# A change to a kernel

A Trainium2 kernel in Tile. Each change is traced through the code before it is run; then its result is given, and at the end why.

## The reference

~~~python
import jax, jax.numpy as jnp
from jax import lax
import numpy as np
D_MODEL = 2048
BATCH = 1
SEQ = 512
DEPTH = 1
D_HGRN = D_MODEL // 2
HGRN_HEAD_DIM = 128
HGRN_HEADS = D_HGRN // HGRN_HEAD_DIM
D_CONV = D_MODEL - D_HGRN
D_MIX = D_HGRN + D_CONV
CONV_WIDTH = 3
CHUNK = 64
D_FF = -(-8 * D_MODEL // (3 * 256)) * 256
EPS = 1e-6
SPLIT_SIZES = (D_HGRN, D_HGRN, D_HGRN, D_HGRN, D_HGRN, D_CONV, D_CONV, D_CONV)
D_IN_PROJ = sum(SPLIT_SIZES)
SPLIT_OFFSETS = [int(o) for o in np.cumsum(SPLIT_SIZES)[:-1]]
kernel_name = "bidir_hgrn2_shortconv_hybrid"
def _rmsnorm(x, w):
    x32 = x.astype(jnp.float32)
    y = x32 * lax.rsqrt(jnp.mean(x32 * x32, axis=-1, keepdims=True) + EPS)
    return (y * w.astype(jnp.float32)).astype(x.dtype)
def _lower_bounds(lb_param):
    c = jnp.cumsum(jax.nn.softmax(lb_param.astype(jnp.float32), axis=0), axis=0)
    return c - c[0:1]
def _chunk_recurrence(q, k, v, log_f):
    bsz, s, h, dk = q.shape
    dv = v.shape[-1]
    n = s // CHUNK
    def to_chunks(t):
        return t.reshape(bsz, n, CHUNK, h, t.shape[-1]).transpose(1, 0, 3, 2, 4)
    mask = jnp.tril(jnp.ones((CHUNK, CHUNK), dtype=bool))[:, :, None]
    def step(state, inp):
        qi, ki, vi, gi = inp
        b = jnp.cumsum(gi, axis=-2)
        o_inter = jnp.einsum('bhck,bhkv->bhcv', qi * jnp.exp(b), state)
        diff = b[..., :, None, :] - b[..., None, :, :]
        decay = jnp.exp(jnp.where(mask, diff, -jnp.inf))
        scores = jnp.einsum('bhtk,bhsk,bhtsk->bhts', qi, ki, decay)
        o_intra = jnp.einsum('bhts,bhsv->bhtv', scores, vi)
        b_last = b[..., -1:, :]
        new_state = state * jnp.exp(b_last)[..., 0, :, None] + jnp.einsum(
            'bhck,bhcv->bhkv', ki * jnp.exp(b_last - b), vi)
        return new_state, o_inter + o_intra
    state0 = jnp.zeros((bsz, h, dk, dv), jnp.float32)
    _, o = lax.scan(step, state0, (to_chunks(q), to_chunks(k), to_chunks(v), to_chunks(log_f)))
    return o.transpose(1, 0, 3, 2, 4).reshape(bsz, s, h, dv)
def _hgrn2_mixer(q_pre, fz_fwd, fz_bwd, i_pre, gate, lb_f, lb_b, norm_w):
    bsz, s, _ = q_pre.shape
    def heads(t):
        return t.reshape(bsz, s, HGRN_HEADS, HGRN_HEAD_DIM).astype(jnp.float32)
    q = jax.nn.silu(heads(q_pre))
    v = heads(i_pre)
    def gates(fz, lb):
        lb = lb.reshape(HGRN_HEADS, HGRN_HEAD_DIM)
        log_f = jnp.logaddexp(jnp.log(lb), jnp.log1p(-lb) + jax.nn.log_sigmoid(heads(fz)))
        return -jnp.expm1(log_f), log_f
    k_f, g_f = gates(fz_fwd, lb_f)
    k_b, g_b = gates(fz_bwd, lb_b)
    o_fwd = _chunk_recurrence(q, k_f, v, g_f)
    flip = lambda t: jnp.flip(t, axis=1)
    o_bwd = flip(_chunk_recurrence(flip(q), flip(k_b), flip(v), flip(g_b)))
    o = _rmsnorm(o_fwd + o_bwd, norm_w.reshape(HGRN_HEADS, HGRN_HEAD_DIM))
    o = o.reshape(bsz, s, D_HGRN) * jax.nn.silu(gate.astype(jnp.float32))
    return o.astype(q_pre.dtype)
def _short_conv_mixer(b_gate, c_gate, h, conv_w):
    u = c_gate * h
    rhs = conv_w[:, None, :].astype(u.dtype)
    y = lax.conv_general_dilated(u, rhs, window_strides=(1,), padding=((1, 1),),
                                 dimension_numbers=('NWC', 'WIO', 'NWC'),
                                 feature_group_count=D_CONV)
    return b_gate * y
def setup_inputs(seed: int = 0) -> dict:
    key = jax.random.key(seed)
    ks = jax.random.split(key, 12)
    f32 = jnp.float32
    nrm = lambda k, shape, fan_in: jax.random.normal(k, shape, f32) * (fan_in ** -0.5)
    return {
        "x": jax.random.normal(ks[0], (BATCH, SEQ, D_MODEL), f32),
        "attn_norm_w": 1.0 + 0.02 * jax.random.normal(ks[1], (DEPTH, D_MODEL), f32),
        "w_in": nrm(ks[2], (DEPTH, D_MODEL, D_IN_PROJ), D_MODEL),
        "lb_fwd": 0.1 * jax.random.normal(ks[3], (DEPTH, D_HGRN), f32),
        "lb_bwd": 0.1 * jax.random.normal(ks[4], (DEPTH, D_HGRN), f32),
        "hgrn_norm_w": 1.0 + 0.02 * jax.random.normal(ks[5], (DEPTH, D_HGRN), f32),
        "conv_w": nrm(ks[6], (DEPTH, CONV_WIDTH, D_CONV), CONV_WIDTH),
        "w_out": nrm(ks[7], (DEPTH, D_MIX, D_MODEL), D_MIX),
        "ffn_norm_w": 1.0 + 0.02 * jax.random.normal(ks[8], (DEPTH, D_MODEL), f32),
        "w_gate_up": nrm(ks[9], (DEPTH, D_MODEL, 2 * D_FF), D_MODEL),
        "w_down": nrm(ks[10], (DEPTH, D_FF, D_MODEL), D_FF),
        "final_norm_w": 1.0 + 0.02 * jax.random.normal(ks[11], (D_MODEL,), f32),
    }
def reference(x, attn_norm_w, w_in, lb_fwd, lb_bwd, hgrn_norm_w, conv_w, w_out,
              ffn_norm_w, w_gate_up, w_down, final_norm_w):
    lbs_f = _lower_bounds(lb_fwd)
    lbs_b = _lower_bounds(lb_bwd)
    for l in range(DEPTH):
        h = _rmsnorm(x, attn_norm_w[l])
        proj = jnp.einsum('bsd,de->bse', h, w_in[l])
        q_pre, fz_f, fz_b, i_pre, gate, b_gate, c_gate, h_conv = jnp.split(proj, SPLIT_OFFSETS, axis=-1)
        y_rec = _hgrn2_mixer(q_pre, fz_f, fz_b, i_pre, gate, lbs_f[l], lbs_b[l], hgrn_norm_w[l])
        y_conv = _short_conv_mixer(b_gate, c_gate, h_conv, conv_w[l])
        mixed = jnp.concatenate([y_rec, y_conv], axis=-1)
        x = x + jnp.einsum('bse,ed->bsd', mixed, w_out[l])
        h2 = _rmsnorm(x, ffn_norm_w[l])
        g, u = jnp.split(jnp.einsum('bsd,df->bsf', h2, w_gate_up[l]), 2, axis=-1)
        x = x + jnp.einsum('bsf,fd->bsd', jax.nn.silu(g) * u, w_down[l])
    return _rmsnorm(x, final_norm_w)
_drawn_inputs = setup_inputs
def setup_inputs(seed=0):
    import zlib
    import numpy as np
    out = dict(_drawn_inputs(seed))
    spreads = {}
    factors = {'hgrn_norm_w': 7.588, 'ffn_norm_w': 4.744, 'final_norm_w': 2.903}
    for name, (base, spread) in spreads.items():
        noise = np.random.default_rng([zlib.crc32(name.encode()), seed]).standard_normal(out[name].shape)
        drawn = base * np.exp(spread * noise) if base else spread * noise
        out[name] = __import__('jax').numpy.asarray(drawn.astype(out[name].dtype))
    for name, factor in factors.items():
        out[name] = (out[name] * factor).astype(out[name].dtype)
    return out
~~~

## The kernel

This version passes the check below.

~~~python
import math
from contextlib import ExitStack
import concourse.bass as bass
import concourse.tile as tile
from concourse import mybir
F32 = mybir.dt.float32
F32R = mybir.dt.float32r
I32 = mybir.dt.int32
AF = mybir.ActivationFunctionType
ALU = mybir.AluOpType
PSUM = bass.MemoryType.PSUM
DRAM = bass.MemoryType.DRAM
P = 128
T = 512
DM = 2048
KT = DM // P
NH = 8
NCV = 8
DFF = 5632
FT = DFF // P
EPS = 1e-6
KBLOCKS = [16, 16, 12]
H = T // 2
QW = 8 * P
PRE = 10
RAWB, HLB = 4, 5
SPN, TPN, HPN = 39, 8, 18
C_ATT, C_LBF, C_LBB, C_HN, C_CV, C_FFN, C_FIN = 0, 16, 24, 32, 40, 64, 80
NSM = 96
def vap(t, off, dims):
    a = t[:]
    return bass.AP(a.tensor, a.offset + off, [list(a.ap[0])] + [list(d) for d in dims])
class K:
    def __init__(self, ctx, tc):
        self.tc, self.nc, self.ctx = tc, tc.nc, ctx
        self.n = 0
        self.const = self.pool(ctx, "const", 1)
        self.wp = self.pool(ctx, "wp", 3)
        self.dp = self.pool(ctx, "dp", 1, DRAM)
    def pool(self, ctx, name, bufs, space=None, **kw):
        if space is not None:
            kw["space"] = space
        return ctx.enter_context(self.tc.tile_pool(name=name, bufs=bufs, **kw))
    def nm(self, s):
        self.n += 1
        return f"{s}_{self.n}"
    def slot(self, dt=F32, pool=None):
        return (pool or self.tp).tile([P, T], dt, tag="s", name=self.nm("s"))
    def bank(self, tag):
        return self.ps.tile([P, T], F32, tag=tag, name=self.nm(tag), bufs=self.banks[tag])
    def constants(self, small):
        nc = self.nc
        c = self.const
        self.mhalf = c.tile([P, 4], F32, name="mhalf")
        nc.vector.memset(self.mhalf, -0.5)
        warm = c.tile([P, 4], F32, name="warm")
        nc.scalar.activation(warm, self.mhalf, AF.Sigmoid)
        self.sm = c.tile([P, NSM], F32, name="sm")
        nc.scalar.dma_start(out=self.sm, in_=small)
        self.ones = c.tile([P, P], F32, name="ones")
        nc.gpsimd.memset(self.ones, 1.0)
        self.ident = c.tile([P, P], F32, name="ident")
        self.block_diag(self.ident, 1)
    def block_diag(self, e, B):
        nc = self.nc
        n = P // B
        nc.gpsimd.affine_select(e, self.ones, [[-B, n], [0, B]], ALU.is_ge, 0.0, 0, 1)
        nc.gpsimd.affine_select(e, e, [[B, n], [0, B]], ALU.is_ge, 0.0, B - 1, -1)
    def rec_constants(self, pool):
        nc = self.nc
        self.masks = []
        prev = self.ident
        for lb in range(7):
            if lb < 6:
                e = pool.tile([P, P], F32, tag="eq", name=f"eq{lb}", bufs=2)
                self.block_diag(e, 2 << lb)
            else:
                e = self.ones
            m = pool.tile([P, P], I32, name=f"mask{lb}")
            nc.vector.tensor_tensor(out=m, in0=e, in1=prev, op=ALU.subtract)
            self.masks.append(m)
            prev = e
        d = pool.tile([P, 16], F32, name="lb_d")
        lb = self.sm[:, C_LBF:C_LBF + 16]
        nc.vector.tensor_tensor(out=d, in0=lb, in1=lb, op=ALU.subtract)
        base = pool.tile([P, 16], F32, name="lb_base")
        nc.vector.memset(base, math.e)
        ex = pool.tile([P, 16], F32, name="lb_e")
        nc.gpsimd.tensor_tensor(out=ex, in0=base, in1=d, op=ALU.pow)
        rs = pool.tile([P, 16], F32, name="lb_r")
        nc.vector.reciprocal(out=rs, in_=ex)
        nc.vector.tensor_tensor(out=ex, in0=ex, in1=rs, op=ALU.mult)
        self.lb = pool.tile([P, 16], F32, name="lb")
        nc.vector.tensor_tensor(out=self.lb, in0=ex, in1=ex, op=ALU.subtract)
        self.omlb = pool.tile([P, 16], F32, name="omlb")
        nc.vector.tensor_scalar(out=self.omlb, in0=self.lb, scalar1=-1.0, scalar2=1.0,
                                op0=ALU.mult, op1=ALU.add)
    def sub(self, out, a, b):
        self.nc.vector.tensor_tensor(out=out, in0=a, in1=b, op=ALU.subtract)
    def add(self, out, a, b):
        self.nc.vector.tensor_tensor(out=out, in0=a, in1=b, op=ALU.add)
    def mul(self, out, a, b):
        self.nc.vector.tensor_tensor(out=out, in0=a, in1=b, op=ALU.mult)
    def split(self, hi, lo, src):
        self.nc.scalar.copy(hi, src)
        self.sub(lo, src, hi.bitcast(F32))
    def split_scaled(self, hi, lo, src, w):
        self.nc.scalar.activation(hi, src, AF.Copy, scale=w)
        self.nc.vector.scalar_tensor_tensor(out=lo, in0=src, scalar=w, in1=hi.bitcast(F32),
                                            op0=ALU.mult, op1=ALU.subtract)
    def hl(self, src, w=None, pool=None):
        pool = pool or self.sp
        hi, lo = self.slot(F32R, pool), self.slot(F32R, pool)
        if w is None:
            self.split(hi, lo, src)
        else:
            self.split_scaled(hi, lo, src, w)
        return hi, lo
    def load(self, dram, n=DM, pieces=1):
        raw = self.wp.tile([P, DM], F32, tag="raw", name=self.nm("raw"), bufs=RAWB)
        c = n // pieces
        for i in range(pieces):
            s = slice(i * c, (i + 1) * c)
            self.nc.sync.dma_start(out=raw[:, s], in_=dram[:, s])
        return raw
    def wsplit(self, src, n=QW, pieces=1):
        hi = self.wp.tile([P, QW], F32R, tag="hi", name=self.nm("hi"), bufs=HLB)
        lo = self.wp.tile([P, QW], F32R, tag="lo", name=self.nm("lo"), bufs=HLB)
        c = n // pieces
        for i in range(pieces):
            s = slice(i * c, (i + 1) * c)
            self.split(hi[:, s], lo[:, s], src[:, s])
        return hi, lo
    def weights(self, dram, n=DM, pieces=1):
        raw = self.load(dram, n, pieces)
        p = max(1, pieces * QW // n)
        return [self.wsplit(raw[:, c:min(c + QW, n)], min(QW, n - c), p) for c in range(0, n, QW)]
    def mm3(self, out, ahi, alo, bhi, blo, start, stop, **kw):
        mm = self.nc.tensor.matmul
        mm(out, ahi, bhi, start=start, stop=False, **kw)
        mm(out, ahi, blo, start=False, stop=False, **kw)
        mm(out, alo, bhi, start=False, stop=stop, **kw)
    def gemm(self, ws, act, t0=0, tn=T, tick=None):
        ps = self.bank("g")
        n = len(act)
        for k in range(n):
            hi, lo = ws[k // 8]
            s = slice((k % 8) * P, (k % 8 + 1) * P)
            ah, al = act[k]
            self.mm3(ps[:, :tn], hi[:, s], lo[:, s], ah[:, t0:t0 + tn], al[:, t0:t0 + tn],
                     k == 0, k == n - 1)
            if tick and k in (3, 7, 11, 15):
                tick()
        return ps
    def rstd(self, sq, n, tn=T):
        for r in self.rstd_steps(sq, n, tn):
            pass
        return r
    def rstd_steps(self, sq, n, tn=T):
        nc = self.nc
        g = tn // P
        ps = self.bank("m")
        for i in range(g):
            nc.tensor.matmul(ps[:, i:i + 1], sq[:, i * P:(i + 1) * P], self.ones[:, 0:1],
                             start=True, stop=True)
        ms = self.const.tile([P, 4], F32, tag="rs_ms", name=self.nm("ms"), bufs=2)
        nc.vector.tensor_scalar(out=ms[:, :g], in0=ps[:, :g], scalar1=1.0 / n, scalar2=EPS,
                                op0=ALU.mult, op1=ALU.add)
        rc = self.const.tile([P, 4], F32, tag="rs_rc", name=self.nm("rc"), bufs=2)
        nc.gpsimd.tensor_tensor(out=rc[:, :g], in0=ms[:, :g], in1=self.mhalf[:, :g], op=ALU.pow)
        diag = self.slot()
        nc.vector.tensor_tensor(
            out=vap(diag, 0, [[P, g], [1, P]]), in0=vap(self.ident, 0, [[0, g], [1, P]]),
            in1=vap(rc, 0, [[1, g], [0, P]]), op=ALU.mult)
        yield
        pb = self.bank("m")
        nc.tensor.matmul(pb[:, :tn], self.ones, diag[:, :tn], start=True, stop=True)
        yield rc, pb
    def stationary(self, Kt, B):
        kc = self.slot()
        self.nc.scalar.copy(vap(kc, 0, [[2 * B, T // (2 * B)], [B, 2], [1, B]]),
                            vap(Kt, 0, [[2 * B, T // (2 * B)], [T + B, 2], [1, B]]))
        return kc
    def recurrence(self, q, Kt, T1, V, res):
        nc = self.nc
        rp = self.rp
        Qt = rp.tile([P, 2, T], F32, tag="Q", name=self.nm("Q"))
        self.mul(Qt[:, 0, :], q, T1[:, 1, :])
        self.mul(Qt[:, 1, :], q, T1[:, 0, :])
        A = rp.tile([P, 4, T], F32, tag="A", name=self.nm("A"))
        kd = self.slot()
        self.add(kd, Kt[:, 0, :], Kt[:, 1, :])
        self.mul(kd, kd, q)
        kc = self.stationary(Kt, 1)
        yield
        yield
        dc = self.bank("m")
        for g in range(4):
            nc.tensor.matmul(dc[:, g:g + 1], kd[:, g * P:(g + 1) * P], self.ones[:, 0:1],
                             start=True, stop=True)
        Ad = vap(A, 0, [[T + P, 4], [1, P]])
        self.mul(Ad, vap(self.ident, 0, [[0, 4], [1, P]]), vap(dc, 0, [[1, 4], [0, P]]))
        Tl, n = T1, T
        for lb in range(9):
            B = 1 << lb
            if B < P:
                ps = self.bank("r")
                for g in range(4):
                    dims = [[2 * B, P // (2 * B)], [T + B, 2], [1, B]]
                    nc.tensor.matmul(ps[:, g * P:(g + 1) * P], kc[:, g * P:(g + 1) * P],
                                     vap(Qt, g * P, dims), start=True, stop=True)
            elif B == P:
                ps = self.bank("r")
                for g in range(4):
                    d = g % 2
                    t = g ^ 1
                    nc.tensor.matmul(ps[:, g * P:(g + 1) * P], Kt[:, d, g * P:(g + 1) * P],
                                     Qt[:, 1 - d, t * P:(t + 1) * P], start=True, stop=True)
            else:
                for d in range(2):
                    ps = self.bank("r")
                    tq = 256 * (1 - d)
                    for j in range(2):
                        s = 2 * d + j
                        nc.tensor.matmul(ps[:, j * 256:(j + 1) * 256],
                                         Kt[:, d, s * P:(s + 1) * P],
                                         Qt[:, 1 - d, tq:tq + 256], start=True, stop=True)
                    nc.scalar.copy(A[:, 2 * d:2 * d + 2, tq:tq + 256],
                                   vap(ps, 0, [[256, 2], [1, 256]]))
                break
            np_ = T // (2 * B)
            kap = vap(Kt, 0, [[T + B, 2], [2 * B, np_], [1, B]])
            self.mul(kap, kap, vap(Tl, 1, [[n - 1, 2], [2, np_], [0, B]]))
            if 2 * B < P:
                kc = self.stationary(Kt, 2 * B)
            qb = vap(Qt, 0, [[2 * B, np_], [1, B]])
            self.mul(qb, qb, vap(Tl, n + 1, [[2, np_], [0, B]]))
            qf = vap(Qt, T + B, [[2 * B, np_], [1, B]])
            self.mul(qf, qf, vap(Tl, 0, [[2, np_], [0, B]]))
            if B < P:
                Tn = rp.tile([P, 2, n // 2], F32, tag=f"T{n // 2}", name=self.nm("T"))
                self.mul(Tn, vap(Tl, 0, [[n, 2], [2, n // 2]]), vap(Tl, 1, [[n, 2], [2, n // 2]]))
                Tl, n = Tn, n // 2
                nc.vector.copy_predicated(Ad, vap(self.masks[lb], 0, [[0, 4], [1, P]]),
                                          vap(ps, 0, [[P, 4], [1, P]]))
            else:
                nc.scalar.copy(vap(A, P, [[1280, 2], [384, 2], [1, P]]),
                               vap(ps, 0, [[256, 2], [128, 2], [1, P]]))
            yield
        yield "free"
        po = self.bank("r")
        for s in range(4):
            nc.tensor.matmul(po, V[s], A[:, s, :], start=(s == 0), stop=(s == 3))
        res.append(po)
def body(tc, xT, small, wi, wp, wo, wg, wd, out):
    with ExitStack() as ctx:
        k = K(ctx, tc)
        k.constants(small)
        k.sp = k.pool(ctx, "sp", SPN)
        k.tp = k.pool(ctx, "tp", TPN)
        k.ps = k.pool(ctx, "ps", 1, PSUM)
        k.banks = {"g": 4, "r": 3, "m": 1}
        x1d = k.dp.tile([KT, P, T], F32, name="x1d")
        pre = k.dp.tile([PRE, P, T], F32, name="pre")
        xnd = k.dp.tile([KT, P, H], F32, name="xnd")
        md = k.dp.tile([KT, P, T], F32, name="md")
        hd = k.dp.tile([FT, P, T], F32, name="hd")
        with tc.manual_schedule(engines={mybir.EngineType.PE}):
            mhl = mixer(k, ctx, xT, wi, wp, md)
        xn, forms = out_proj(k, xT, mhl, wo, x1d, xnd, pre, wg)
        with tc.manual_schedule(engines={mybir.EngineType.PE}):
            gate_up(k, forms, pre, wg, hd)
        down(k, hd, x1d, wd, out)
def mixer(k, ctx, xT, wi, wp, md):
    nc = k.nc
    rctx = ExitStack()
    k.rp = k.pool(rctx, "rp", 1)
    k.rec_constants(k.rp)
    sm = k.sm
    col = lambda i: sm[:, i:i + 1]
    hT = []
    raw = [k.wp.tile([P, DM], F32, tag="raw", name=k.nm("raw"), bufs=RAWB) for _ in range(2)]
    w0 = []
    for kt in range(KT):
        xs = k.slot()
        nc.sync.dma_start(out=xs, in_=xT[kt])
        if kt % 2 == 0:
            j = kt // 2
            s = slice((j % 4) * T, (j % 4 + 1) * T)
            nc.sync.dma_start(out=raw[j // 4][:, s], in_=wi[0, j // 4, :, s])
        hT.append(k.hl(xs, col(C_ATT + kt)))
        if kt % 2 == 0:
            if kt % 4 == 0:
                w0.append([k.wp.tile([P, QW], F32R, tag=t, name=k.nm(t), bufs=HLB) for t in ("hi", "lo")])
            d = slice((j % 2) * T, (j % 2 + 1) * T)
            k.split(w0[-1][0][:, d], w0[-1][1][:, d], raw[j // 4][:, s])
    pending = []
    free = []
    def tick():
        if pending:
            got = next(pending[0], "end")
            if got == "end":
                pending.pop(0)
            free.append(got)
    def values_mm(w, first):
        if first:
            pss = [k.bank(t) for t in "rrrg"]
            order = [(kt, t) for kt in range(KT) for t in range(4)]
        else:
            two = [k.bank("g") for _ in range(2)]
            pss = [two[t // 2] for t in range(4)]
            order = [(kt, t) for t in range(4) for kt in range(KT)]
        outs = [pss[t][:, o:o + 256] for t in range(4) for o in [0 if first else (t % 2) * 256]]
        for i, (kt, t) in enumerate(order):
            hi, lo = w[kt // 4]
            e = slice((kt % 4) * 256, (kt % 4 + 1) * 256)
            s = slice(t * P, (t + 1) * P)
            k.mm3(outs[t], hT[kt][0][:, s], hT[kt][1][:, s], hi[:, e], lo[:, e],
                  kt == 0, kt == KT - 1)
            if i % 8 == 7:
                tick()
        return outs
    def values(pss):
        vs = []
        for t in range(4):
            v = k.rp.tile([P, 256], F32, tag="v", name=k.nm("v"), bufs=8)
            nc.scalar.activation(v, pss[t], AF.Copy, scale=rk[:, t:t + 1])
            vs.append(v)
        return vs
    def proj_mm(i):
        return k.gemm(k.weights(wp[i]), hT, tick=tick)
    def evac(ps, pool=None):
        z = k.slot(pool=pool)
        k.mul(z, ps, R)
        return z
    def proj(i, pool=None):
        return evac(proj_mm(i), pool)
    psv = values_mm(w0, True)
    ps0 = [proj_mm(0)]
    ssum = k.slot(pool=k.sp)
    for kt in range(KT):
        xs = k.slot()
        nc.sync.dma_start(out=xs, in_=xT[kt])
        if kt == 0:
            nc.scalar.activation(ssum, xs, AF.Square)
        else:
            nc.scalar.activation(xs, xs, AF.Square)
            k.add(ssum, ssum, xs)
    ps0.append(proj_mm(1))
    rcol, rps = k.rstd(ssum, DM)
    R = k.slot(pool=k.sp)
    nc.scalar.copy(R, rps)
    rk = k.rp.tile([P, 4], F32, name="rk")
    nc.vector.tensor_copy(out=rk, in_=rcol)
    V = values(psv)
    mixed = {}
    mhl = []
    def again(i):
        if i in mixed:
            m = mixed[i]
        else:
            m = k.slot()
            nc.sync.dma_start(out=m, in_=md[i])
        return k.hl(m, pool=k.hp if i < 9 else None)
    def keep(i, m):
        if i >= KT - 2:
            mixed[i] = m
        else:
            nc.sync.dma_start(out=md[i], in_=m)
    def head_rest(h, q, Kt, T1, vs, get_gt):
        res = []
        yield from k.recurrence(q, Kt, T1, vs, res)
        o = k.slot()
        nc.scalar.copy(o, res[0])
        sq = k.slot()
        nc.scalar.activation(sq, o, AF.Square)
        yield
        for r in k.rstd_steps(sq, P):
            if r is None:
                yield
        k.mul(o, o, r[1])
        nc.vector.scalar_tensor_tensor(out=o, in0=o, scalar=col(C_HN + h), in1=get_gt[0],
                                       op0=ALU.mult, op1=ALU.mult)
        keep(h, o)
    for h in range(NH):
        hh = (h % 2) * P
        vs = [v[:, hh:hh + P] for v in V]
        q = evac(ps0[0], k.sp) if h == 0 else proj(4 * h, k.sp)
        s = k.slot()
        nc.scalar.activation(s, q, AF.Sigmoid)
        k.mul(q, q, s)
        z0 = evac(ps0[1]) if h == 0 else proj(4 * h + 1)
        if h:
            while "free" not in free:
                tick()
        free.clear()
        Kt = k.rp.tile([P, 2, T], F32, tag="K", name=k.nm("K"))
        T1 = k.rp.tile([P, 2, T], F32, tag="T512", name=k.nm("T1"))
        for d in range(2):
            z = z0 if d == 0 else proj(4 * h + 2)
            c = d * 8 + h
            nc.scalar.activation(T1[:, d, :], z, AF.Sigmoid)
            nc.scalar.activation(Kt[:, d, :], z, AF.Sigmoid, scale=-1.0)
            nc.vector.tensor_scalar(out=T1[:, d, :], in0=T1[:, d, :],
                                    scalar1=k.omlb[:, c:c + 1], scalar2=k.lb[:, c:c + 1],
                                    op0=ALU.mult, op1=ALU.add)
            nc.vector.tensor_scalar_mul(out=Kt[:, d, :], in0=Kt[:, d, :],
                                        scalar1=k.omlb[:, c:c + 1])
        gt = []
        pending.append(head_rest(h, q, Kt, T1, vs, gt))
        if len(pending) == 1:
            tick()
        g = proj(4 * h + 3, k.sp)
        s = k.slot()
        nc.scalar.activation(s, g, AF.Sigmoid)
        k.mul(g, g, s)
        gt.append(g)
        if h % 2 == 1 and h < NH - 1:
            w = [x for j in range(2) for x in k.weights(wi[(h + 1) // 2, j])]
            V = values(values_mm(w, False))
    for j in range(NCV):
        b = proj(32 + 3 * j)
        cg = proj(32 + 3 * j + 1)
        hc = proj(32 + 3 * j + 2)
        u = k.const.tile([P, T + 2], F32, tag="u", name=k.nm("u"), bufs=1)
        nc.vector.memset(u[:, 0:1], 0.0)
        nc.vector.memset(u[:, T + 1:T + 2], 0.0)
        k.mul(u[:, 1:T + 1], cg, hc)
        w = [col(C_CV + 3 * j + i) for i in range(3)]
        y = k.slot(pool=k.sp if 8 + j >= KT - 2 else None)
        nc.vector.tensor_scalar_mul(out=y, in0=u[:, 0:T], scalar1=w[0])
        for i in (1, 2):
            nc.vector.scalar_tensor_tensor(out=y, in0=u[:, i:T + i], scalar=w[i], in1=y,
                                           op0=ALU.mult, op1=ALU.add)
        k.mul(y, y, b)
        keep(8 + j, y)
        if j == 1:
            while pending:
                tick()
            rctx.close()
            k.hp = k.pool(ctx, "hp", HPN, reuse_waits="tile")
        if j >= 1:
            while len(mhl) < min(9, 2 * j):
                mhl.append(again(len(mhl)))
    while len(mhl) < KT:
        mhl.append(again(len(mhl)))
    return mhl
def norm_rows(k, ssum):
    _, pb = k.rstd(ssum, DM, H)
    R = k.slot()
    k.nc.scalar.copy(R[:, :H], pb[:, :H])
    return R[:, :H]
def out_proj(k, xT, mhl, wo, x1d, xnd, pre, wg):
    nc = k.nc
    xn = []
    F = {}
    def form(name, j, src, pool=None):
        f = k.slot(F32R, pool or k.sp)
        k.split(f[:, :H], f[:, H:], src)
        F[name, j] = (f[:, :H], f[:, H:])
    def scale(h, kt):
        x = xn[h][kt]
        nc.vector.scalar_tensor_tensor(out=x, in0=x, scalar=k.sm[:, C_FFN + kt:C_FFN + kt + 1],
                                       in1=R, op0=ALU.mult, op1=ALU.mult)
        return x
    def first(f):
        t = first_products(k, F, wg, f)
        nc.sync.dma_start(out=pre[f], in_=t)
    order = [j + 8 * i for j in range(8) for i in range(2)]
    for h in range(2):
        ts = slice(h * H, (h + 1) * H)
        pairs = [k.slot(pool=k.sp) for _ in range(8)]
        xn.append([pairs[kt % 8][:, (kt // 8) * H:(kt // 8 + 1) * H] for kt in range(KT)])
        sums = ssum if h else None
        ssum = k.slot()[:, :H]
        for e in range(KT):
            ws = k.weights(wo[e])
            xs = k.slot()[:, :H]
            nc.sync.dma_start(out=xs, in_=xT[e, :, ts])
            ps = k.gemm(ws, mhl, h * H, H)
            x1 = xn[h][e]
            k.add(x1, ps[:, :H], xs)
            nc.sync.dma_start(out=x1d[e, :, ts], in_=x1)
            if e == 0:
                nc.scalar.activation(ssum, x1, AF.Square)
            else:
                sq = k.slot()[:, :H]
                nc.scalar.activation(sq, x1, AF.Square)
                k.add(ssum, ssum, sq)
            if h and e == 0:
                steps = k.rstd_steps(sums, DM, H)
                next(steps)
            if h and e == 1:
                _, pb = next(steps)
                R = k.slot()[:, :H]
                nc.scalar.copy(R, pb[:, :H])
            if h and 2 <= e < 10:
                for kt in order[2 * e - 4:2 * e - 2]:
                    x = scale(0, kt)
                    nc.sync.dma_start(out=xnd[kt], in_=x)
                    form(("b11", "b21")[kt // 8], kt % 8, x)
    for f in range(3):
        first(f)
    steps = k.rstd_steps(ssum, DM, H)
    next(steps)
    _, pb = next(steps)
    R = k.slot()[:, :H]
    nc.scalar.copy(R, pb[:, :H])
    for j in range(8):
        if 3 + j < PRE:
            first(3 + j)
        tmp = k.slot()
        t1, t2 = tmp[:, :H], tmp[:, H:]
        old = k.slot()
        b12, b22 = scale(1, j), scale(1, 8 + j)
        b11, b21 = old[:, :H], old[:, H:]
        nc.sync.dma_start(out=b11, in_=xnd[j])
        nc.sync.dma_start(out=b21, in_=xnd[8 + j])
        pl = k.hp if j < 3 else None
        p3 = k.hp if j < 4 else None
        k.sub(t1, b12, b11)
        form("t1", j, t1, p3)
        k.sub(t2, b22, t1)
        form("t2", j, t2, p3)
        form("b22", j, b22, p3)
        k.sub(b12, b22, b12)
        form("t3", j, b12, pl)
        k.sub(b21, b21, t2)
        form("t4", j, b21, pl)
    return xn, F
def product(k, ps, w, F, name, start, stop):
    for j in range(8):
        s = slice(j * P, (j + 1) * P)
        bh, bl = F[name, j]
        k.mm3(ps[:, :H], w[0][:, s], w[1][:, s], bh, bl, start and j == 0, stop and j == 7,
              skip_group_check=True)
def first_products(k, F, wg, f):
    raw = k.load(wg[f])
    keep = k.slot()
    a = k.bank("r")
    for i, name in enumerate(("b11", "b21")):
        product(k, a, k.wsplit(raw[:, i * QW:(i + 1) * QW]), F, name, i == 0, i == 1)
        k.nc.scalar.copy(keep[:, i * H:(i + 1) * H], a[:, :H])
    return keep
def gate_up(k, F, pre, wg, hd):
    nc = k.nc
    for f in range(FT):
        r1 = k.load(wg[f])
        r2 = k.load(wg[FT + f])
        a11, a12, a21, a22 = r1[:, :QW], r1[:, QW:], r2[:, :QW], r2[:, QW:]
        g = k.slot()
        v = k.slot()
        c5, c22 = v[:, :H], v[:, H:]
        b, d = k.bank("g"), k.bank("g")
        early = f < PRE
        if early:
            c1 = k.slot()[:, :H]
            nc.sync.dma_start(out=c1, in_=pre[f, :, :H])
            nc.sync.dma_start(out=g[:, :H], in_=pre[f, :, H:])
        else:
            w = k.wsplit(a11)
            product(k, b, w, F, "b11", True, False)
            nc.scalar.copy(g[:, :H], b[:, :H])
        S = a21
        k.add(S, a21, a22)
        w = k.wsplit(S)
        product(k, d, w, F, "t1", True, False)
        nc.scalar.copy(c5, d[:, :H])
        k.sub(S, S, a11)
        w = k.wsplit(S)
        product(k, b, w, F, "t2", early, False)
        if early:
            k.add(g[:, H:], c1, b[:, :H])
        else:
            nc.scalar.copy(g[:, H:], b[:, :H])
            a = k.bank("r")
            w = k.wsplit(a12)
            product(k, a, w, F, "b21", True, True)
            k.add(g[:, :H], g[:, :H], a[:, :H])
        k.sub(a12, a12, S)
        k.sub(S, a22, S)
        w = k.wsplit(S)
        product(k, b, w, F, "t3", False, False)
        if early:
            k.add(c22, c1, b[:, :H])
        else:
            nc.scalar.copy(c22, b[:, :H])
        w = k.wsplit(a12)
        product(k, d, w, F, "b22", False, True)
        k.add(g[:, H:], g[:, H:], d[:, :H])
        w = k.wsplit(a22)
        product(k, b, w, F, "t4", False, True)
        s = k.slot()
        nc.scalar.activation(s, g, AF.Sigmoid)
        k.mul(g, g, s)
        k.add(v[:, H:], c22, c5)
        k.mul(g[:, H:], g[:, H:], v[:, H:])
        if early:
            k.add(c5, c1, b[:, :H])
            k.mul(g[:, :H], g[:, :H], c5)
        else:
            k.mul(g[:, :H], g[:, :H], b[:, :H])
        nc.sync.dma_start(out=hd[f], in_=g)
def down(k, hd, x1d, wd, out):
    nc = k.nc
    acc = []
    f0 = 0
    for nb in KBLOCKS:
        hid = []
        for i in range(nb):
            t = k.slot()
            nc.sync.dma_start(out=t, in_=hd[f0 + i])
            hid.append(k.hl(t, pool=k.hp if i < 9 else None))
        w = [wd[d, :, f0 * P:(f0 + nb) * P] for d in range(KT)]
        if f0 + nb == FT:
            for h in range(2):
                last(k, w, nb, hid, acc, out, h)
        else:
            for d in range(KT):
                if f0 == 0:
                    t = k.slot(pool=k.sp)
                    nc.sync.dma_start(out=t, in_=x1d[d])
                    acc.append(t)
                ps = k.gemm(k.weights(w[d], nb * P), hid)
                k.add(acc[d], acc[d], ps)
        f0 += nb
def last(k, w, nb, hid, acc, out, h):
    nc = k.nc
    ts = slice(h * H, (h + 1) * H)
    ssum = k.slot()[:, :H]
    for d in range(KT):
        ps = k.gemm(k.weights(w[d], nb * P), hid, h * H, H)
        a = acc[d][:, ts]
        k.add(a, a, ps[:, :H])
        if d == 0:
            nc.scalar.activation(ssum, a, AF.Square)
        else:
            sq = k.slot()[:, :H]
            nc.scalar.activation(sq, a, AF.Square)
            k.add(ssum, ssum, sq)
        nc.scalar.activation(a, a, AF.Copy, scale=k.sm[:, C_FIN + d:C_FIN + d + 1])
    _, pb = k.rstd(ssum, DM, H)
    for d in range(KT):
        a = acc[d][:, ts]
        k.mul(a, a, pb[:, :H])
        (nc.sync if d % 2 else nc.scalar).dma_start(out=out[d, :, ts], in_=a)
def layout(x, attn_norm_w, w_in, lb_fwd, lb_bwd, hgrn_norm_w, conv_w, w_out, ffn_norm_w,
           w_gate_up, w_down, final_norm_w):
    import numpy as np
    c = np.ascontiguousarray
    cols = lambda v: np.asarray(v).reshape(-1, P).T
    x, w_in, w_out = np.asarray(x), np.asarray(w_in)[0], np.asarray(w_out)[0]
    wgu, wdn = np.asarray(w_gate_up)[0], np.asarray(w_down)[0]
    conv = np.asarray(conv_w)[0].reshape(3, 8, P).transpose(2, 1, 0).reshape(P, 24)
    small = np.concatenate([cols(attn_norm_w), cols(lb_fwd), cols(lb_bwd), cols(hgrn_norm_w), conv,
                            cols(ffn_norm_w), cols(final_norm_w)], axis=1)
    win = w_in.reshape(KT, P, 64, P)
    order = []
    for h in range(NH):
        order += [h, 8 + h, 16 + h, 32 + h]
    for j in range(NCV):
        order += [40 + j, 48 + j, 56 + j]
    wp = win[:, :, order, :].transpose(2, 1, 0, 3).reshape(56, P, DM)
    wi = w_in[:, 3072:4096].reshape(2, 8, P, 4, 256).transpose(3, 0, 2, 1, 4).reshape(4, 2, P, DM)
    return {
        "xT": c(x[0].T).reshape(KT, P, T),
        "small": c(small),
        "wi": c(wi),
        "wp": c(wp),
        "wo": c(w_out.reshape(KT, P, KT, P).transpose(2, 1, 0, 3).reshape(KT, P, DM)),
        "wg": c(wgu.reshape(KT, P, 2 * FT, P).transpose(2, 1, 0, 3).reshape(2 * FT, P, DM)),
        "wd": c(wdn.reshape(FT, P, KT, P).transpose(2, 1, 0, 3).reshape(KT, P, DFF)),
    }
def kernel(**inputs):
    import numpy as np
    import concourse.bacc as _bacc
    from concourse.bass_utils import run_bass_kernel_spmd as _run
    arrays = layout(**inputs)
    nc = _bacc.Bacc("TRN2", target_bir_lowering=False, num_devices=1)
    args = [nc.dram_tensor(n, a.shape, mybir.dt.from_np(a.dtype), kind="ExternalInput").ap()
            for n, a in arrays.items()]
    args.append(nc.dram_tensor("outT", (KT, P, T), F32, kind="ExternalOutput").ap())
    with tile.TileContext(nc) as tc:
        body(tc, *args)
    r = _run(nc, [arrays], core_ids=[0])
    got = r.results[0]["outT"]
    return np.ascontiguousarray(got.reshape(DM, T).T).reshape(1, T, DM)
~~~

## The check

Each version is built for the chip and then run in the instruction-level simulator with its race detector on. The run must end, and the outputs must be finite and agree with the reference within bounds. A version can fail by a data race, a semaphore race, a deadlock, NaN or inf, wrong values, a read of memory that it has not written, or a refusal by the build. The simulator fills memory that was never written with NaN and refuses most reads of bytes that still belong to an earlier tile. Tile gives a tile its slot at its first write; tiles of one tag take their slots in the order in which the code first writes them, while other ready work may be reordered; a deadlock over slots is found when the kernel is built.

## Change 1, to the kernel above

~~~diff
--- before.py
+++ after.py
@@ -268,7 +268,8 @@
         with tc.manual_schedule(engines={mybir.EngineType.PE}):
             mhl = mixer(k, ctx, xT, wi, wp, md)
         xn, forms = out_proj(k, xT, mhl, wo, x1d, xnd, pre, wg)
-        with tc.manual_schedule(engines={mybir.EngineType.PE}):
+        E = mybir.EngineType
+        with tc.manual_schedule(engines={E.PE, E.DVE, E.Activation}):
             gate_up(k, forms, pre, wg, hd)
         down(k, hd, x1d, wd, out)
 def mixer(k, ctx, xT, wi, wp, md):
@@ -542,65 +543,113 @@
         product(k, a, k.wsplit(raw[:, i * QW:(i + 1) * QW]), F, name, i == 0, i == 1)
         k.nc.scalar.copy(keep[:, i * H:(i + 1) * H], a[:, :H])
     return keep
+class Pair:
+    def __init__(self, k, f, wg, pre, hd):
+        self.k, self.f, self.pre, self.hd = k, f, pre, hd
+        self.early = f < PRE
+        r1, r2 = k.load(wg[f]), k.load(wg[FT + f])
+        self.a11, self.a12, self.a21, self.a22 = r1[:, :QW], r1[:, QW:], r2[:, :QW], r2[:, QW:]
+        self.S = self.a21
+    def tiles(self):
+        k = self.k
+        self.g, self.v = k.slot(), k.slot()
+        self.c5, self.c22 = self.v[:, :H], self.v[:, H:]
+        self.b, self.d = k.bank("g"), k.bank("g")
+        if self.early:
+            self.c1 = k.slot()[:, :H]
+            k.nc.sync.dma_start(out=self.c1, in_=self.pre[self.f, :, :H])
+            k.nc.sync.dma_start(out=self.g[:, :H], in_=self.pre[self.f, :, H:])
+    def sop(self, p):
+        k = self.k
+        if p == 5:
+            k.add(self.S, self.a21, self.a22)
+        elif p == 6:
+            k.sub(self.S, self.S, self.a11)
+        elif p == 3:
+            k.sub(self.a12, self.a12, self.S)
+        elif p == 7:
+            k.sub(self.S, self.a22, self.S)
+    def src(self, p):
+        return {1: self.a11, 2: self.a12, 3: self.a12, 4: self.a22}.get(p, self.S)
+    def product(self, p, w, F):
+        k = self.k
+        if p == (5 if self.early else 1):
+            self.tiles()
+        if p == 2:
+            self.a = k.bank("r")
+        bank, name, start, stop = {
+            1: ("b", "b11", True, False), 2: ("a", "b21", True, True), 3: ("d", "b22", False, True),
+            4: ("b", "t4", False, True), 5: ("d", "t1", True, False),
+            6: ("b", "t2", self.early, False), 7: ("b", "t3", False, False)}[p]
+        product(k, getattr(self, bank), w, F, name, start, stop)
+    def gather(self, out):
+        k = self.k
+        if self.early:
+            k.add(out, self.c1, self.b[:, :H])
+        else:
+            k.nc.scalar.copy(out, self.b[:, :H])
+    def post(self, p):
+        k, g = self.k, self.g
+        lo, hi = g[:, :H], g[:, H:]
+        if p == 1:
+            self.gather(lo)
+        elif p == 5:
+            k.nc.scalar.copy(self.c5, self.d[:, :H])
+        elif p == 6:
+            self.gather(hi)
+        elif p == 2:
+            k.add(lo, lo, self.a[:, :H])
+        elif p == 3:
+            k.add(hi, hi, self.d[:, :H])
+            self.s = k.slot()
+            k.nc.scalar.activation(self.s, g, AF.Sigmoid)
+        elif p == 7:
+            self.gather(self.c22)
+            k.mul(g, g, self.s)
+            k.add(self.c22, self.c22, self.c5)
+            k.mul(hi, hi, self.c22)
+        elif p == 4:
+            if self.early:
+                self.gather(self.c5)
+                k.mul(lo, lo, self.c5)
+            else:
+                k.mul(lo, lo, self.b[:, :H])
+            k.nc.sync.dma_start(out=self.hd[self.f], in_=g)
 def gate_up(k, F, pre, wg, hd):
-    nc = k.nc
-    for f in range(FT):
-        r1 = k.load(wg[f])
-        r2 = k.load(wg[FT + f])
-        a11, a12, a21, a22 = r1[:, :QW], r1[:, QW:], r2[:, :QW], r2[:, QW:]
-        g = k.slot()
-        v = k.slot()
-        c5, c22 = v[:, :H], v[:, H:]
-        b, d = k.bank("g"), k.bank("g")
-        early = f < PRE
-        if early:
-            c1 = k.slot()[:, :H]
-            nc.sync.dma_start(out=c1, in_=pre[f, :, :H])
-            nc.sync.dma_start(out=g[:, :H], in_=pre[f, :, H:])
-        else:
-            w = k.wsplit(a11)
-            product(k, b, w, F, "b11", True, False)
-            nc.scalar.copy(g[:, :H], b[:, :H])
-        S = a21
-        k.add(S, a21, a22)
-        w = k.wsplit(S)
-        product(k, d, w, F, "t1", True, False)
-        nc.scalar.copy(c5, d[:, :H])
-        k.sub(S, S, a11)
-        w = k.wsplit(S)
-        product(k, b, w, F, "t2", early, False)
-        if early:
-            k.add(g[:, H:], c1, b[:, :H])
-        else:
-            nc.scalar.copy(g[:, H:], b[:, :H])
-            a = k.bank("r")
-            w = k.wsplit(a12)
-            product(k, a, w, F, "b21", True, True)
-            k.add(g[:, :H], g[:, :H], a[:, :H])
-        k.sub(a12, a12, S)
-        k.sub(S, a22, S)
-        w = k.wsplit(S)
-        product(k, b, w, F, "t3", False, False)
-        if early:
-            k.add(c22, c1, b[:, :H])
-        else:
-            nc.scalar.copy(c22, b[:, :H])
-        w = k.wsplit(a12)
-        product(k, d, w, F, "b22", False, True)
-        k.add(g[:, H:], g[:, H:], d[:, :H])
-        w = k.wsplit(a22)
-        product(k, b, w, F, "t4", False, True)
-        s = k.slot()
-        nc.scalar.activation(s, g, AF.Sigmoid)
-        k.mul(g, g, s)
-        k.add(v[:, H:], c22, c5)
-        k.mul(g[:, H:], g[:, H:], v[:, H:])
-        if early:
-            k.add(c5, c1, b[:, :H])
-            k.mul(g[:, :H], g[:, :H], c5)
-        else:
-            k.mul(g[:, :H], g[:, :H], b[:, :H])
-        nc.sync.dma_start(out=hd[f], in_=g)
+    L = HLB - 1
+    steps = []
+    for f in range(FT + 1):
+        for p in (1, 5, 4, 2, 6, 3, 7):
+            g = f - (p == 4)
+            if 0 <= g < FT and not (g < PRE and p < 3):
+                steps.append((g, p))
+    pairs = {}
+    ws = {}
+    def pair(f):
+        if f < FT and f not in pairs:
+            pairs[f] = Pair(k, f, wg, pre, hd)
+        return pairs.get(f)
+    def sop(i):
+        if i < len(steps):
+            f, p = steps[i]
+            pair(f).sop(p)
+            if p == 6:
+                pair(f + 1)
+    def wsplit(i):
+        if i < len(steps):
+            f, p = steps[i]
+            ws[i] = k.wsplit(pair(f).src(p))
+    sop(0)
+    for i in range(L):
+        sop(i + 1)
+        wsplit(i)
+    for i, (f, p) in enumerate(steps):
+        if i:
+            pairs[steps[i - 1][0]].post(steps[i - 1][1])
+        sop(i + L + 1)
+        wsplit(i + L)
+        pairs[f].product(p, ws.pop(i), F)
+    pairs[steps[-1][0]].post(steps[-1][1])
 def down(k, hd, x1d, wd, out):
     nc = k.nc
     acc = []
~~~

### Trace

1. Hunks.
 - `body`: the `manual_schedule` around `gate_up` grows from PE to PE, DVE and Activation.
 - `class Pair`: holds two `raw` tiles for one `f`, the `s` slots `g`, `v`, `c1`, `s`, the `g` banks `b`, `d` and the `r` bank `a`. Its methods include `sop` (in-place sums on `a21` and `a12`), `src`, `product`, `post`.
 - `gate_up`: becomes a software pipeline over `steps`, with `L = HLB - 1 = 4`. Product 4 of a pair moves into the next pair's steps.

2. The step list. With p in (1,5,4,2,6,3,7), g = f-1 for p = 4, and p < 3 dropped when g < 10:
 - f=0 gives 0:(0,5), 1:(0,6), 2:(0,3), 3:(0,7). The (−1,4) entry is rejected by `0 <= g`.
 - f=1 gives 4:(1,5), 5:(0,4), 6:(1,6), 7:(1,3), 8:(1,7).
 - f=10 gives (10,1), (10,5), (9,4), (10,2), (10,6), (10,3), (10,7).
 - f=44 gives only (43,4).

3. `hi`/`lo` slots, 5 each. Before product i the code has split up to i+4, so live splits are i..i+4, which is five. Split i+4 takes the slot of i-1, and product i-1 stands earlier in the PE order. No cycle arises there, even with three engines in fixed order.

4. `raw` slots, 4, two per pair. `pair(f + 1)` is called inside `sop` at (f,6), and its loads need the slots of pair f-1.
 - Early pairs: the last read of pair 0 is the split of step 5, (0,4), while pair 2 is requested in `sop(6)`, written just before `wsplit(5)`. Does that block? The waiting instruction is a load on the sync queue, not in the manual set. DVE's next work, `wsplit(5)`, does not read pair 2. The first DVE reader of pair 2 is `sop` of (2,5), which is later. The loads can be satisfied.
 - Late pairs: (f-1,4) is two places before (f,6), so its split is already written.
 - The end: `pair(44)` returns None and nobody uses it. `pair(43)` serves (43,4).

5. `s` slots of `tp`, 8. Pair f keeps `g`, and if early `v` and `c1`, until `post(4)`, which follows the first product of pair f+1. `s` ends at `post(7)`. The peak is pair f's 3 plus pair f+1's 3, and `s` of f+1 comes after the old pair is released. That fits in 8.

6. PSUM `g` banks, 4. Early: pair f+1 first writes `d` at (f+1,5) and `b` at (f+1,6). Pair f's `d` was last read in `post(3)`, and its `b` is read in `post(4)`, written before product (f+1,6). Late: `b` is first written at (f,1), with only pair f-1's `b` still live. At most four are live. Each of `b`, `d`, `a` is its own bank, so one group's `start` cannot clear another group's written-bits. `b` starts at product 6 if early, otherwise at 1; `d` starts at 5; `a` at 2.

7. Partial-sum reads. `post(i-1)` is written before product i. `post(6)` reads `b` before product 7 adds to it, `post(7)` before product 4 adds, and `post(5)` reads `d` before product 3 adds. Tile orders same-bank accesses of two engines, so these reads see the intended prefixes. `post(3)` takes the sigmoid of `g` when low half (pre tile, or 1 plus 2) and high half (6 plus 3) are both complete.

8. In-place operands. The needed values are: product 5 with a21+a22, product 6 with that minus a11, product 3 with a12 minus the latter, product 7 with a22 minus it, and product 2 with the unmodified a12. All of 5, 6 and 7 live in `self.S = self.a21`. The main loop writes `sop(i + L + 1)` and then `wsplit(i + L)`, so the sum of step n+1 is always applied before the split of step n. Question: does any adjacent pair of steps share the modified buffer?
 - (f,6),(f,3): sop 3 writes a12, split 6 reads S. Independent.
 - (f,3),(f,7): sop 7 writes S, split 3 reads a12. Independent, and split 6 is already written.
 - (1,5),(0,4),(1,6): sop(6) in step 6 precedes the split of step 5, but the split of step 4, which reads S, is earlier. Right.
 - f=10: (10,5), (9,4), (10,2), (10,6): split 5 is well before sop 6. Split 2 of a12 precedes sop 3, since (10,6) lies between. Right.
 - f=0: (0,5),(0,6) are adjacent, because neither 4 nor 2 lies between them. This one needs a run by hand.

9. Prologue by hand.
 - `sop(0)`: `k.add(self.S, self.a21, self.a22)`, S = a21+a22.
 - i=0: `sop(i + 1)` is step 1, (0,6): `k.sub(self.S, self.S, self.a11)`, S = a21+a22−a11. Then `wsplit(0)` takes `pair(0).src(5)`, which falls to the default `self.S`. It splits a21+a22−a11.
 - i=1: `sop(2)` changes a12, and `wsplit(1)` splits the same S again.
 
 Steps 0 and 1 therefore carry the same stationary weights. Tile keeps the traced read-after-write order, so no schedule restores the old S; this is an ordered wrong read, not a race.

10. Effect. Product (0,5) lacks a11·t1, with t1 = b12−b11 the difference of normalised activations of the two token halves. `c5` goes into `c22`, the up values of the second 256 tokens. `d` also keeps that product and is added to the high half of `g`, the gate values. Both are wrong by an amount of their own size for hidden tile f=0: 128 of 5632 features, all of tokens 256..511. Nothing later recomputes them; `hd[0]` is stored and `down` uses it in every output column. About 2.3% of the hidden features being wholly wrong gives roughly 0.15 relative error in the feed-forward term for those tokens. `ffn_norm_w` is scaled by 4.744, so that term is large beside the residual. This is far above rounding size. All values stay finite.

11. Remaining places. Operands keep their engines: PSUM is read by DVE and Activation only, each DVE add has at most one PSUM input, and DMA touches SBUF and DRAM only. Inside the method, `product(k, ...)` resolves to the module function. `self.a` is set at p = 2 before `post(2)`. `c1` is used only when early. No unwritten bytes are read: `v[:, :H]` is written at `post(5)`, `c22` at `post(7)`.

12. Weighing. Slots, banks and order across the three manual engines show no cycle, and no unordered access was found. The certain fault is the prologue, where the sum for (0,6) overwrites S before the split for (0,5). The build should succeed, the run should end, and the output for the second half of the tokens should be finite but well off the reference.

Verdict before the run: it gives wrong values (chance of passing: 4 in 100).

### Result

The version gave wrong values.

~~~text
output 0 (1, 512, 2048): relative error 1.521e-01 (under 2e-2 is asked for); farthest at (0, 506, 989): 2.3365390300750732 for -1.369178295135498
~~~

## Trying a fix

Step 9 of the trace already found this fault: `sop(1)` overwrites `S` of pair 0 before `wsplit(0)`. The printed relative error 1.521e-01 matches step 10's estimate of roughly 0.15, and the farthest position, (0, 506, 989), is token 506, inside the affected range 256..511.

~~~diff
--- before.py
+++ after.py
@@ -642,6 +642,6 @@
     sop(0)
     for i in range(L):
+        wsplit(i)
         sop(i + 1)
-        wsplit(i)
     for i, (f, p) in enumerate(steps):
         if i:
~~~

`wsplit(0)` now reads a21 + a22 before `sop(1)` subtracts a11. The prologue still ends with `sop(4)` applied and four splits written, so the main loop continues unchanged. Its adjacent steps never share the modified buffer. No slot, bank or tile is added: five split pairs and four `raw` tiles remain the limits. The remaining risk is a smaller error hidden behind the first, but recounting the seven products and their posts finds none. Chance of passing: 95 in 100.

The patched version passed the check.

The pass confirms that the exchanged prologue lines give outputs within bounds, and that slots, banks and the three fixed engine orders hold in the simulator; the patched version was not run on a chip. The patch cures the fault and keeps the whole software pipeline. Only `sop(1)` needs to stand behind the split before it. The patch puts `sop(2)` to `sop(4)` behind theirs as well, in the prologue alone. Four splits still precede the main loop, which keeps its order. No other place needs mending.

## Why change 1 failed

The deciding rule comes from the code: an in-place update must follow the last read of the old value. The earlier kernel was protected by `w = k.wsplit(S)` straight after each sum written into `S`. The main loop is safe in the order that the prologue had, because (f-1,4) or (f,2) stands between (f,5) and (f,6). The wrong order is the program's own, so a chip would compute the same wrong product.

The trace in hindsight. The verdict before the run was right, and by the real cause. Step 9 decided it, after step 8 had singled out (0,5),(0,6) as adjacent steps on one buffer.

Step 10's "roughly 0.15" is an estimate for the feed-forward term of tokens 256..511 alone, while the message gives the error of the whole output. The weighting against the residual and against the unaffected tokens was not worked out, and the closeness of the two numbers does not prove it.

The failing result settles that the build and the run ended. The patched version's pass, with the main loop unchanged, settles in the simulator the questions of steps 3 to 7 over slots, banks and the three fixed orders.

To carry over. When a loop with in-place operand sums is turned into a software pipeline, list the steps that share a buffer and lie no further apart than the sums run ahead of the splits (here adjacent steps), the prologue's first pair included, and check that each split is written before the next sum overwrites its source.
